# A change to a kernel

A Trainium2 kernel in raw Bass. Each change is traced through the code before it is run; then its result is given, and at the end why.

## The inputs

From the reference program:

~~~python
D_MODEL = 1024
BATCH = 1
SEQ = 2048
DEPTH = 1
HEAD_DIM = 64
N_HEADS_A = 8
N_KV_A = 2
N_HEADS_B = 8
D_A = N_HEADS_A * HEAD_DIM
D_KV_A = N_KV_A * HEAD_DIM
D_B = N_HEADS_B * HEAD_DIM
D_MIX = D_A + D_B
D_IN = D_A + 2 * D_KV_A + 3 * D_B
D_FF = 4 * D_MODEL
D_PLE = 256
GRID_W = 64
ROPE_THETA = 10000.0
ROPE_HALF = HEAD_DIM // 2
Q_BLOCK = 128
DILATED_PATTERNS = ((128, 1), (512, 4), (2048, 16))
N_BUCKETS = 32
MAX_DISTANCE = 1024
EPS = 1e-6
NEG_BIG = -1e30
kernel_name = "hymba_axial_gqa_dilated_swa_encoder_layer"
_drawn_inputs = setup_inputs
def setup_inputs(seed: int = 0) -> dict:
    key = jax.random.key(seed)
    ks = jax.random.split(key, 20)
    nrm = lambda k, shape, scale: jax.random.normal(k, shape, jnp.float32) * scale
    gain = lambda k, shape: 1.0 + 0.05 * jax.random.normal(k, shape, jnp.float32)
    return {
        "x": nrm(ks[0], (BATCH, SEQ, D_MODEL), 1.0),
        "p": nrm(ks[1], (DEPTH, BATCH, SEQ, D_PLE), 1.0),
        "w_in": nrm(ks[2], (DEPTH, D_MODEL, D_IN), D_MODEL ** -0.5),
        "g_attn_pre": gain(ks[3], (DEPTH, D_MODEL)),
        "g_q": gain(ks[4], (DEPTH, HEAD_DIM)),
        "g_k": gain(ks[5], (DEPTH, HEAD_DIM)),
        "g_out_a": gain(ks[6], (DEPTH, D_A)),
        "g_out_b": gain(ks[7], (DEPTH, D_B)),
        "w_out": nrm(ks[8], (DEPTH, D_MIX, D_MODEL), D_MIX ** -0.5),
        "g_attn_post": gain(ks[9], (DEPTH, D_MODEL)),
        "rel_bias": nrm(ks[10], (N_BUCKETS, N_HEADS_B), 0.5),
        "g_mlp_pre": gain(ks[11], (DEPTH, D_MODEL)),
        "w_ff1": nrm(ks[12], (DEPTH, D_MODEL, D_FF), D_MODEL ** -0.5),
        "w_ff2": nrm(ks[13], (DEPTH, D_FF, D_MODEL), D_FF ** -0.5),
        "g_mlp_post": gain(ks[14], (DEPTH, D_MODEL)),
        "g_ple": gain(ks[15], (DEPTH, D_MODEL)),
        "w_ple_gate": nrm(ks[16], (DEPTH, D_MODEL, D_MODEL), D_MODEL ** -0.5),
        "w_ple_proj": nrm(ks[17], (DEPTH, D_PLE, D_MODEL), D_PLE ** -0.5),
    }
def setup_inputs(seed=0):
    import zlib
    import numpy as np
    out = dict(_drawn_inputs(seed))
    spreads = {}
    factors = {'g_ple': 23.875}
    for name, (base, spread) in spreads.items():
        noise = np.random.default_rng([zlib.crc32(name.encode()), seed]).standard_normal(out[name].shape)
        drawn = base * np.exp(spread * noise) if base else spread * noise
        out[name] = __import__('jax').numpy.asarray(drawn.astype(out[name].dtype))
    for name, factor in factors.items():
        out[name] = (out[name] * factor).astype(out[name].dtype)
    return out
~~~

## The kernel

This version passes the check below. Parts that the changes do not touch are left out, as marked.

~~~python
import math
from contextlib import ExitStack
import numpy as np
import concourse.bass as bass
from concourse import mybir
from concourse.alu_op_type import AluOpType as ALU
F32 = mybir.dt.float32
F32R = mybir.dt.float32r
ACT = mybir.ActivationFunctionType
AXX = mybir.AxisListType.X
P = 128
D = 1024
# ... lines 13 to 16 left out
D_FF = 4096
KD = D // P
BT = 512
TT = BT // P
# ... lines 21 to 26 left out
BANK = 512
CH = 2048
NBIAS = 33
NRAW, NSPL = 3, 2
# ... lines 31 to 35 left out
PAIRS = ((0, 0), (0, 1), (1, 0))
# ... lines 37 to 88 left out
class FeedInputs:
    CW = 1024
# ... lines 91 to 100 left out
    def load_consts(self, sp, gates, gains):
        for i, g in enumerate(gates):
            sp.dma_start(self.gate_in[:, i, :], g).then_inc(self.const_in, 16)
        for i, g in enumerate(gains):
            sp.dma_start(self.g_row[:, i, :], row_broadcast(g)).then_inc(self.const_in, 16)
    def load_w(self, sp, chunks):
        for C, chunk in enumerate(chunks):
# ... lines 108 to 114 left out
def project_phase(nc, x, w_in, g_pre, g_q, g_k, rope, ident_d, rel_bias, onehot, scr, step, ident):
# ... lines 116 to 127 left out
    with ExitStack() as ctx:
# ... lines 129 to 144 left out
        w_sp = [k.sb(f"w_split{h}", [P, NSPL, CH], F32R) for h in range(2)]
# ... lines 146 to 157 left out
        acc, tp, bias_bank = bank[0:4], bank[4:6], bank[6:8]
# ... lines 159 to 164 left out
        tp_done, hi_done, lo_done = (k.sem(n) for n in ("tp_done", "hi_done", "lo_done"))
        w_in_dma = k.sems("w_dma", NRAW)
        w_hi, w_lo, w_used = k.sem("w_hi"), k.sem("w_lo"), k.sem("w_used")
        acc_done, evicted = k.sem("acc_done"), k.sem("evicted")
# ... lines 169 to 178 left out
        def _(sp):
# ... lines 180 to 232 left out
            for n, s in enumerate(w_in_dma):
# ... lines 234 to 236 left out
        def _(pool):
            pool.memset(zrow[:], 0.0).then_inc(pad_out, 1)
            pool.sem_inc(w_lo, NRAW)
            pool.sem_inc(w_used, 1)
# ... lines 241 to 249 left out
            with pool.Fori(0, NBLK // 2) as it:
                for c in range(2 * NCH):
# ... lines 252 to 256 left out
                    else:
                        pool.wait_ge(w_used, it * 8 + 4 * pu + [0, 3, 5, 7].index(prev) + 2)
                    pool.sem_inc(step, 1)
                    pool.tensor_scalar(w_sp[0][:, half, :], w_raw[:, slot, :], 1.0, 0.0, ALU.mult, ALU.add
                                       ).then_inc(w_hi, 1)
                    pool.wait_ge(w_hi, it * (2 * NCH) + c + 1)
                    pool.tensor_tensor(w_sp[1][:, half, :], w_raw[:, slot, :], w_sp[0][:, half, :].bitcast(F32),
                                       ALU.subtract).then_inc(w_lo, 1)
        @block.tensor
        def _(pe):
            def turn(nb, t):
                pe.wait_ge(xn_done, nb * TT + t + 1)
                for half in range(2):
                    if not (isinstance(nb, int) and t == 0):
                        pe.wait_ge(lo_done, (nb * TT + t) * 2 + half - 1)
                    for j in range(4):
                        kk = 4 * half + j
                        mm = pe.transpose(tp[half][:, j * P:(j + 1) * P], xn[:, t % 2, kk * P:(kk + 1) * P], ident[:])
                    mm.then_inc(tp_done, 1)
# ... lines 276 to 279 left out
            with pe.Fori(0, NBLK // 2) as it:
                for u in range(2):
                    b = it * 2 + u
                    for i in range(NCH):
# ... lines 284 to 290 left out
                        w = [h[:, c % NSPL, :].rearrange("p (k n) -> p k n", k=n_k) for h in w_sp]
                        for t in range(TT):
                            if i == 0:
                                pe.wait_ge(lo_done, b * (2 * TT) + 2 * t + 2)
                            if first:
                                pe.wait_ge(evicted, b * (NG * TT) + TT * g + t + 1)
                            for kk in range(n_k):
                                for q, (a, m) in enumerate(PAIRS):
                                    mm = pe.matmul(acc[t][:, 0:width], xT[u][a][:, k0 + kk, t * P:(t + 1) * P],
                                                   w[m][:, kk, :], start=first and kk == 0 and q == 0,
                                                   stop=last and kk == n_k - 1 and q == 2)
                            if last:
                                mm.then_inc(acc_done, 1)
                        if not last:
                            mm.then_inc(w_used, 1)
# ... lines 306 to 315 left out
        def _(act):
# ... lines 317 to 331 left out
            with act.Fori(0, NBLK // 2) as it:
                for u in range(2):
                    b = it * 2 + u
                    for i in range(NCH):
# ... lines 336 to 344 left out
                        if i == NCH - 1 or GROUP_OF[i + 1] != g:
                            for t in range(TT):
                                act.wait_ge(acc_done, b * (NG * TT) + TT * g + t + 1)
                                if g <= 1:
                                    n = (NHA, NKV)[g] * HD
                                    act.wait_ge(qs_free, b * (2 * TT) + TT * g + t + 1)
                                    act.activation((qs, ks)[g][:, t, :], acc[t][:, 0:n], ACT.Copy)
                                    act.wait_ge(sq_free, b * (2 * TT) + TT * g + t + 1)
                                    if g == 1:
                                        act.wait_ge(st_out[t], b * 64 + 16)
                                        act.activation(st[:, t, 0:P], acc[t][:, P:2 * P], ACT.Copy)
                                    act.activation(sq[:, t, 0:n], acc[t][:, 0:n], ACT.Square).then_inc(evicted, 1)
# ... lines 357 to 360 left out
                                else:
                                    m = g - 1
                                    act.wait_ge(st_out[t], b * 64 + 16 + 16 * m)
                                    act.activation(st[:, t, :], acc[t][:], ACT.Copy,
# ... lines 365 to 381 left out
        def _(ve):
# ... lines 383 to 393 left out
            def lo_part(nb, t, par):
                for half in range(2):
                    at = (slice(None), slice(4 * half, 4 * half + 4), slice(t * P, (t + 1) * P))
                    ve.wait_ge(hi_done, (nb * TT + t) * 2 + half + 1)
                    ve.tensor_tensor(xT[par][1][at], tp[half][:].rearrange("p (k n) -> p k n", k=4),
                                     xT[par][0][at].bitcast(F32), ALU.subtract).then_inc(lo_done, 1)
# ... lines 400 to 478 left out
def mixer_a_phase(nc, scr, step, ident, heads, w_ff2, w_late):
    NT = S // P
    G = NHA // NKV
    NC = 2 * G
    NR = 4
    with ExitStack() as ctx:
# ... lines 485 to 506 left out
        score = ctx.enter_context(nc.psum_tensor("mixa_score", [P, 4 * BANK], F32))
        turned = [ctx.enter_context(nc.psum_tensor(f"mixa_turned{i}", [P, BANK], F32)) for i in range(2)]
        out_acc = [ctx.enter_context(nc.psum_tensor(f"mixa_out_acc{i}", [P, BANK], F32)) for i in range(2)]
# ... lines 510 to 516 left out
        t_done, hi_done, lo_done, pv_done = (k.sem(n) for n in ("t_done", "hi_done", "lo_done", "pv_done"))
# ... lines 518 to 534 left out
        def _(sp):
# ... lines 536 to 582 left out
            def store_sums(n):
                sp.wait_ge(wt_done, n * 5 + 5)
                for i, at in enumerate((4, 5, 1, 0, 2)):
# ... lines 586 to 613 left out
        def _(pool):
# ... lines 615 to 619 left out
            pool.sem_inc(lo_done, 2)
# ... lines 621 to 698 left out
        def _(pe):
            def turn_queries(V, g, bank, first=False):
# ... lines 701 to 703 left out
                for h in range(G):
                    mm = pe.transpose(bank[:, h * P:(h + 1) * P], q_in[:, (G * g + h) * P:(G * g + h + 1) * P], ident[:])
                mm.then_inc(qt_done, 1)
            def scores(V, g, c):
# ... lines 708 to 712 left out
                for j in range(2):
                    kc = 2 * half + j
                    at = 2 * (c % 2) + j
                    for part in range(2):
                        mm = pe.matmul(score[:, at * BANK:(at + 1) * BANK], qT[g][:, h, :],
                                       kT[g][part][:, kc * BANK:(kc + 1) * BANK], start=part == 0, stop=part == 1)
                mm.then_inc(sc_done, 1)
            def values(U, g, s):
                half = s // (NT // 2)
                pe.wait_ge(lo_done, U * NT + s + 3)
# ... lines 723 to 726 left out
                for part in range(2):
                    mm = pe.matmul(out_acc[half][:], v_hl[:, s, g, :], pT[part][:, s % NR, :],
                                   start=s % (NT // 2) == 0 and part == 0,
                                   stop=s % (NT // 2) == NT // 2 - 1 and part == 1)
                mm.then_inc(pv_done, 1)
            def fold_out(count, half):
                pe.wait_ge(o_done, count)
                for h in range(G):
                    mm = pe.transpose(out_acc[half][:, h * P:(h + 1) * P], oT[:, half, h * P:(h + 1) * P], ident[:])
                mm.then_inc(fold_done, 1)
# ... lines 737 to 739 left out
            for n in range(2 * NT // 4):
# ... lines 741 to 745 left out
                for j in range(4):
                    mm = pe.transpose(turn_banks[n % 6][:, j * P:(j + 1) * P], k_raw[:, j0 + j, g * P:(g + 1) * P],
                                      ident[:])
                mm.then_inc(kt_done, 1)
# ... lines 750 to 757 left out
            with pe.Fori(0, NT) as it:
                for w in range(2):
                    U = it * 2 + w
                    for s in range(NT):
                        if s in (0, NT // 2):
                            pe.wait_ge(exp_done, U * NC + (G if s == 0 else NC))
                        pe.wait_ge(lo_done, U * NT + s + 1)
                        for h in range(G):
                            mm = pe.transpose(turned[s % 2][:, h * P:(h + 1) * P], prob[w][:, h, s * P:(s + 1) * P],
                                              ident[:])
                        mm.then_inc(t_done, 1)
# ... lines 769 to 784 left out
        def _(act):
# ... lines 786 to 814 left out
            with act.Fori(0, NT) as it:
                for w in range(2):
                    U = it * 2 + w
                    for s in range(NT):
# ... lines 819 to 823 left out
                        elif s % 2 == 0:
# ... lines 825 to 835 left out
        def _(ve):
# ... lines 837 to 863 left out
            with ve.Fori(0, NT) as it:
                for w in range(2):
                    U = it * 2 + w
                    for s in range(NT):
                        ve.wait_ge(hi_done, U * NT + s + 1)
                        ve.tensor_tensor(pT[1][:, s % NR, :], turned[s % 2][:], pT[0][:, s % NR, :].bitcast(F32),
                                         ALU.subtract).then_inc(lo_done, 1)
# ... lines 871 to 884 left out
def mixer_b_phase(nc, scr, step, ident, heads, feed, consts, chunks):
# ... lines 886 to 889 left out
    SLOTS = 4
    with ExitStack() as ctx:
# ... lines 892 to 908 left out
        score = [ctx.enter_context(nc.psum_tensor(f"mixb_score{i}", [P, 2 * BANK], F32)) for i in range(2)]
        turned = [ctx.enter_context(nc.psum_tensor(f"mixb_turned{i}", [P, BANK], F32)) for i in range(2)]
        out_acc = [ctx.enter_context(nc.psum_tensor(f"mixb_out_acc{i}", [P, BANK], F32)) for i in range(2)]
# ... lines 912 to 918 left out
        t_done, hi_done, lo_done, pv_done = (k.sem(n) for n in ("t_done", "hi_done", "lo_done", "pv_done"))
# ... lines 920 to 978 left out
        def _(pool):
# ... lines 980 to 992 left out
            def tables(par):
                near = t_near[:].rearrange("p (v n) -> p v n", v=7)
                for i, v in enumerate((0, 4)):
# ... lines 996 to 1061 left out
        def _(pe):
            def prepare(h, m):
# ... lines 1064 to 1069 left out
                for j in range(4):
                    mm = pe.transpose(pre_banks[m % (6 if first else 2)][:, j * P:(j + 1) * P],
                                      src[:, 4 * (m % 4) + j, :], ident[:])
                mm.then_inc(pre_done, 1)
            def scores(N, par, n):
# ... lines 1075 to 1093 left out
                for part in range(2):
                    t = kT[par][part][:, b * P:b * P + PAD]
                    ends = bass.AP(t.tensor, t.offset, [[SW, P], [SUB, RES], [P + PAD, 2], [1, PAD]])
                    mm = pe.matmul(sc[:, at:at + P], q, ends, start=part == 0, stop=part == 1)
                mm.then_inc(sc_done, 1)
            def turn(N, n):
                pe.wait_ge(exp_done, N + 1)
                for half in range(2):
                    if not (isinstance(N, int) and N == 0):
                        pe.wait_ge(lo_done, N * 2 + half - 1)
                    for j in range(0 if half else first_tile(n), 4):
                        c = 4 * half + j
                        mm = pe.transpose(turned[half][:, j * P:(j + 1) * P], prob[:, n % SLOTS, c * P:(c + 1) * P],
                                          ident[:])
                    mm.then_inc(t_done, 1)
            def values(N, h, par, n):
# ... lines 1110 to 1113 left out
                pe.wait_ge(lo_done, N * 2 + 2)
# ... lines 1115 to 1117 left out
                for c, vt in enumerate(tiles, c0):
                    mm = pe.matmul(out_acc[n % 2][:, 0:2 * P], v_hl[par][:, vt, :],
                                   pT[:, n % 2, c, :, :].rearrange("p h n -> p (h n)"), start=c == c0, stop=c == NK - 1)
                mm.then_inc(pv_done, 1)
            def fold_out(count, n):
                pe.wait_ge(o_done, count)
                for part in range(2):
                    mm = pe.transpose(out_acc[n % 2][:, part * P:(part + 1) * P], oT[:, n % 2, part * P:(part + 1) * P],
                                      ident[:])
                mm.then_inc(fold_done, 1)
# ... lines 1128 to 1200 left out
        def _(ve):
# ... lines 1202 to 1215 left out
            def add_bias(N, par, n):
# ... lines 1217 to 1225 left out
                for i, (a, z, table) in enumerate(parts):
# ... lines 1227 to 1230 left out
            def turned_lo(N, n):
                for half in range(2):
# ... lines 1233 to 1235 left out
                    ve.tensor_tensor(at[:, :, 1, :], turned[half][:, j * P:].rearrange("p (c n) -> p c n", n=P),
                                     at[:, :, 0, :].bitcast(F32), ALU.subtract).then_inc(lo_done, 1)
# ... lines 1238 to 1270 left out
def feed_phase(nc, x, w_ff2, w_tail, pT_d, scr, out, step, ident, feed):
    CW, NR4 = feed.CW, feed.NR4
    NF = 8
    GROUPS = D_FF // (NF * P)
    NP = 7
    HALF = BT // 2
    FF = [c for g in range(GROUPS) for c in
          [("f", g, j) for j in range(NF)] + [("m", g, n, q) for n in range(NP) for q in range(2)]]
# ... lines 1279 to 1282 left out
    ADDS = [(n, t, area, sign) for n in range(NP) for t in range(2) for area, sign in GOES_TO[n]]
    NA = len(ADDS)
    read_by = lambda n, t: max(i for i, a in enumerate(ADDS) if a[:2] == (n, t)) + 1
    same = lambda i: [k for k, a in enumerate(ADDS) if a[1:3] == ADDS[i][1:3]]
    before = lambda i: max([k for k in same(i) if k < i], default=max(same(i)) - NA)
# ... lines 1288 to 1297 left out
    NFF, NG1, NG3, NCHB = len(FF), len(G1), len(G3), len(FF) + len(G1) + len(G3)
# ... lines 1299 to 1305 left out
    with ExitStack() as ctx:
# ... lines 1307 to 1316 left out
        comb = k.sb("comb", [P, 2, NP, 4, HALF], F32R)
        w_raw = k.sb("w_raw", [P, NR4, CW])
        w_sp = feed.w_first + [k.sb(f"w_split{i}", [P, 2, CW], F32R) for i in range(2, NSPL4)]
# ... lines 1320 to 1323 left out
        acc, tp, fb = bank[0:4], bank[4:6], bank[6:8]
        w_dma, out_dma = feed.w_dma, feed.out_dma
        w_hi, w_lo, w_used = k.sem("w_hi"), k.sem("w_lo"), k.sem("w_used")
# ... lines 1327 to 1329 left out
        xn_done, tp_done, hi_done, lo_done = (k.sem(n) for n in ("xn_done", "tp_done", "hi_done", "lo_done"))
        acc_done, ev_act, ev_dve = k.sem("acc_done"), k.sem("ev_act"), k.sem("ev_dve")
# ... lines 1332 to 1339 left out
        zT = [flat(h, 3, 7).rearrange("p (k n) -> p k n", k=KD) for h in range(2)]
# ... lines 1341 to 1343 left out
        mixed = lambda h, m: comb[:, h, 2:NP, m, :]
# ... lines 1345 to 1348 left out
        turn_at = lambda b: 8 + 12 * b
        acc_at = lambda b: 8 + 72 * b
        act_at = lambda b: 8 + 16 * b
        dve_at = lambda b: NA * GROUPS * b
        comb_at = lambda b, g: NCOMB * (1 + GROUPS * b + g)
        step_at = lambda b, g, m: 4 * GROUPS * b + 4 * g + m + 1
# ... lines 1355 to 1364 left out
        def _(sp):
            def load_y(b, row, t):
                if t > 0:
                    sp.wait_ge(xn_done, turn_at(b) + t)
# ... lines 1369 to 1386 left out
            def load_split(C, j, slot):
                if not (isinstance(C, int) and C < NSPL4):
                    sp.wait_ge(w_used, C - NSPL4 + 2)
                sp.dma_start(w_sp[slot][:].bitcast(F32), scr["wG"][j]).then_inc(w_dma[slot], 16)
# ... lines 1391 to 1404 left out
            def body(b, u, end=False):
                row = ((b + 1) % NBLK) * BT
                for i in range(NR4, NFF + NG3 if end else NCHB + NR4):
                    if i < NFF:
                        load_w(b * NFF + i, i, (u * NCHB + i) % NR4)
                    elif i < NCHB:
                        load_split(b * NCHB + (NG1 + i), NG1 + END_AT[i - NFF] if end else i - NFF, (u * NCHB + i) % NR4)
                    else:
                        load_next(b, u, i)
                    if i in LOAD_Y and not end:
                        load_y(b, row, LOAD_Y[i])
                    if i == P_LOAD:
                        if end:
                            sp.wait_ge(p_lo, b + 1)
                        else:
                            sp.wait_ge(xn_done, turn_at(b) + 4)
# ... lines 1421 to 1424 left out
                    if end:
                        continue
                    t = i - (NFF + 7)
# ... lines 1428 to 1430 left out
                    if 1 <= t <= TT:
                        sp.wait_ge(xn_done, turn_at(b) + 4 + t)
# ... lines 1433 to 1446 left out
        def _(pool):
# ... lines 1448 to 1451 left out
            def split(C, slot, nth):
                pool.wait_ge(w_dma[slot], nth * 16)
                pool.wait_ge(w_used, C - NSPL4 + 2)
                pool.sem_inc(step, 1)
                pool.tensor_scalar(w_sp[slot][:, 0, :], w_raw[:, slot, :], 1.0, 0.0, ALU.mult, ALU.add).then_inc(w_hi, 1)
            def low(slot):
                pool.tensor_tensor(w_sp[slot][:, 1, :], w_raw[:, slot, :], w_sp[slot][:, 0, :].bitcast(F32),
                                   ALU.subtract).then_inc(w_lo, 1)
            OWN = NF * GROUPS
            def two_blocks(it):
                for u in range(2):
                    own, ff = 0, 0
                    for i in range(NFF):
                        at = u * NCHB + i
                        slot = at % NR4
                        if FF[i][0] == "m":
                            ff += 1
                            pool.wait_ge(w_hi_ff, it * (4 * NP * GROUPS) + (u * 2 * NP * GROUPS + ff))
                            low(slot)
                        else:
                            own += 1
                            split(it * (2 * NCHB) + (NG1 + at), slot, it * (2 * NCHB // NR4) + (NG1 + at) // NR4 + 1)
                            pool.wait_ge(w_hi, it * (2 * OWN) + (u * OWN + own))
                            low(slot)
            with pool.Fori(0, NBLK // 2 - 1) as it:
                two_blocks(it)
            two_blocks(NBLK // 2 - 1)
        @block.tensor
        def _(pe):
            def turn(i, t):
                pe.wait_ge(xn_done, i + 1)
                for half in range(2):
                    if not (isinstance(i, int) and i == 0):
                        pe.wait_ge(lo_done, i * 2 + half - 1)
                    for j in range(4):
                        kk = 4 * half + j
                        mm = pe.transpose(tp[half][:, j * P:(j + 1) * P], xn[:, t % 2, kk * P:(kk + 1) * P], ident[:])
                    mm.then_inc(tp_done, 1)
            def chunk(C, slot, ready, kind, b, what, xs, end=False):
                pe.wait_ge(*ready)
                first_of_chunk = [True]
                def product(dst, lhs, rhs, start, stop):
                    mm = pe.matmul(dst, lhs, rhs, start=start, stop=stop)
                    if first_of_chunk[0]:
                        mm.then_inc(w_used, 1)
                        first_of_chunk[0] = False
                    return mm
                if kind == "f":
                    g, j = what[0], what[1]
                    if g == 0 and j < 2:
                        pe.wait_ge(prod_done, b * 8 + j + 1)
                    else:
                        pe.wait_ge(f_relu, f_at(b) + (NF * g + j - 1))
                    w = [w_sp[slot][:, h, :].rearrange("p (k n) -> p k n", k=KD) for h in range(2)]
                    for kk in range(KD):
                        for q, (a, m) in enumerate(PAIRS):
                            mm = product(fb[j % 2][:], w[a][:, kk, :], xs[m][:, kk, :],
                                         kk == 0 and q == 0, kk == KD - 1 and q == 2)
                    mm.then_inc(f_done, 1)
                    return
                if kind == "m":
                    g, n, pair = what
                    w = [w_sp[slot][:, h, :].rearrange("p (k n) -> p k n", k=2) for h in range(2)]
                    if pair == 0 and n < 3:
                        pe.wait_ge(c_lo, comb_at(b, g) + ((A_AT(3), P_OF(3), S_OF(3))[n] + 1))
                    for t in range(2):
                        if pair == 0 and g == 0 and n < 2:
                            pe.wait_ge(ev_act, act_at(b) + (2 * n + t - 3))
                        elif pair == 0:
                            pe.wait_ge(ev_dve, dve_at(b) + (NA * (g if n > 1 else g - 1) + read_by((n - 2) % NP if n else NP - 1, t)))
                        for kk in range(2):
                            for q, (a, m) in enumerate(PAIRS):
                                mm = product(acc[2 * (n % 2) + t][:], comb[:, a, n, 2 * pair + kk, t * P:(t + 1) * P],
                                             w[m][:, kk, :], pair == 0 and kk == 0 and q == 0,
                                             pair == 1 and kk == 1 and q == 2)
                        if pair == 1:
                            mm.then_inc(acc_done, 1)
                    return
                g, n, pair = what
                w = [w_sp[slot][:, h, :].rearrange("p (k n) -> p k n", k=2) for h in range(2)]
                src = {"ple": pT}.get(kind, xs)
                freed = lambda t: dve_at(b) + (NA * (GROUPS - 1) + read_by(NP - 1 - t // 2, t % 2))
                first, last = pair == 0, pair == 3 or kind == "ple"
                for t in range(TT):
                    dst = fb[t % 2][:] if kind == "ple" else acc[t][:]
                    if kind == "ple" and end:
                        if n == 0 and t >= 2:
                            pe.wait_ge(ple_kept, t - 1)
                        elif n == 1 and t < 2:
                            pe.wait_ge(ple_kept, t + 3)
                        elif n == 1:
                            pe.wait_ge(prod_done, b * 8 + (t + 5))
                    elif kind == "ple":
                        if not (n == 0 and t < 2):
                            pe.wait_ge(prod_done, b * 8 + (4 * n + t + 1))
                    elif first:
                        if kind == "g1" and n == 0:
                            if b is not None:
# ... lines 1550 to 1557 stand in the diff
                        for q, (a, m) in enumerate(PAIRS):
                            mm = product(dst, src[a][:, 2 * pair + kk, t * P:(t + 1) * P], w[m][:, kk, :],
                                         first and kk == 0 and q == 0, last and kk == 1 and q == 2)
                    if last:
                        mm.then_inc(ple_done if kind == "ple" else acc_done, 1)
            for t in range(TT):
                turn(t, t)
            pe.wait_ge(lo_done, 2 * TT)
            for C, c in enumerate(G1):
# ... lines 1567 to 1572 stand in the diff
                split_in = lambda i: (w_dma[slot(i)], landed(b, u, i))
                pe.wait_ge(lo_done, turn_at(b) * 2)
                for i, c in enumerate(FF):
                    chunk(C + i, slot(i), (w_lo, b * NFF + i + 1), c[0], b, c[1:], xT)
                    if i in TURN_Y and not end:
                        turn(turn_at(b) + TURN_Y[i], TURN_Y[i])
                if end:
                    pe.wait_ge(p_lo, b + 2)
                    for i, c in enumerate(G3_END):
# ... lines 1582 to 1588 stand in the diff
                for i, c in enumerate(G1):
                    chunk(C + (NFF + i), slot(NFF + i), split_in(NFF + i), c[0], b, c[1:], xT)
                    if i in TURN_Z:
                        turn(turn_at(b) + (4 + TURN_Z[i]), TURN_Z[i])
                pe.wait_ge(lo_done, turn_at(b) * 2 + 16)
                pe.wait_ge(p_lo, b + 2)
                for i, c in enumerate(G3):
                    at = NFF + NG1 + i
                    chunk(C + at, slot(at), split_in(at), c[0], b, c[1:], zT)
                    if i in TURN_X:
                        turn(turn_at(b) + (8 + TURN_X[i]), TURN_X[i])
            blocks(pe, body)
        @block.scalar
        def _(act):
            def root(i, slot, parts):
                act.wait_ge(rec_done, i + 1)
                act.activation(rstd[:, slot, 0:parts], rec[:, slot, 0:parts], ACT.Sqrt).then_inc(rt_done, 1)
            def kept(q):
                act.wait_ge(ple_done, (NBLK - 1) * 8 + q + 1)
                act.activation(kept_at(q), fb[q % 2][:], ACT.Copy).then_inc(ple_kept, 1)
            def norms(at, h0, sums_read, between=None):
                def square(n):
                    place, t = SQUARES[n]
                    if place == 1:
                        act.wait_ge(*sums_read(t))
                    else:
                        act.wait_ge(h_done, h0 + (t + 1))
                    if n > 0:
                        act.wait_ge(sq_done, at + n)
                    act.activation(junk[:], (total if place == 1 else res)[:, t, :], ACT.Square,
                                   accum_out=ssq[:, TT + n, 0:1]).then_inc(sq_done, 1)
                for what, n in (("s", 0), ("s", 1), ("r", 0), ("r", 1), ("s", 2), ("s", 3), ("r", 2), ("s", 4), ("r", 3),
                                ("s", 5), ("r", 4), ("r", 5), ("s", 6), ("s", 7), ("r", 6), ("r", 7)):
                    if what == "s":
                        square(n)
                    else:
                        root(at + n, TT + n, 1)
                        if between is not None and n < TT:
                            between(n)
            def y_norm(i, t, loaded, src):
                act.wait_ge(*loaded)
                for part in range(2):
                    at = slice(part * D_AB, (part + 1) * D_AB)
                    ins = act.activation(junk[:, at], src[:, at], ACT.Square, accum_out=ssq[:, t % 4, part:part + 1])
                ins.then_inc(sq_done, 1)
                root(i, t % 4, 2)
            def turned_hi(i, t, gain, dst):
                for half in range(2):
                    act.wait_ge(tp_done, i * 2 + half + 1)
                    for j in range(4):
                        kk = 4 * half + j
                        ins = act.activation(dst[0][:, kk, t * P:(t + 1) * P], tp[half][:, j * P:(j + 1) * P], ACT.Copy,
                                             scale=gate_in[:, gain, kk:kk + 1])
                    ins.then_inc(hi_done, 1)
            def to_total(count, n, t):
                act.wait_ge(acc_done, count)
                act.activation(total[:, t, n * BANK:(n + 1) * BANK], acc[t][:], ACT.Copy).then_inc(ev_act, 1)
            for t in range(TT + 1):
                if t < TT:
                    y_norm(t, t, (out_dma[t], 32), total[:, t, :])
                if t > 0:
                    turned_hi(t - 1, t - 1, 0, xT)
            for n in range(2):
                for t in range(TT):
                    to_total(4 * n + t + 1, n, t)
            norms(4, 0, lambda t: (ev_act, 4 + t + 1))
            for t in range(TT):
                turned_hi(TT + t, t, 1, xT)
            def body(b, u, end=False):
                def weight_hi(i):
                    C, slot = b * NCHB + (NG1 + i), (u * NCHB + i) % NR4
                    act.wait_ge(w_dma[slot], landed(b, u, i))
                    act.wait_ge(w_used, C - NSPL4 + 2)
                    act.activation(w_sp[slot][:, 0, :], w_raw[:, slot, :], ACT.Copy).then_inc(w_hi_ff, 1)
                def mixed_hi(g, m):
                    act.wait_ge(s_step, step_at(b, g, m))
                    act.activation(mixed(0, m), sums[:], ACT.Copy).then_inc(c_hi, 1)
                def hidden_hi(g, j):
                    m, half = j // 2, j % 2
                    F = f_at(b) + (NF * g + j)
# ... lines 1669 to 1677 left out
                for i, c in enumerate(FF):
                    if i + 3 < NFF and FF[i + 3][0] == "m":
# ... lines 1680 to 1684 left out
                    elif c[2:] == (0, 0):
                        mixed_hi(c[1], 3)
                    if i in NORM_Y and not end:
                        t = NORM_Y[i]
                        y_norm(norm_at(b) + t, t, (y_dma, b * 144 + 32 * (t + 1)), y_in)
                    if i in TURN_Y and not end:
                        t = TURN_Y[i]
                        turned_hi(turn_at(b) + t, t, 0, xT)
                    if i == P_AT:
                        act.wait_ge(y_dma, b * 144 + (16 if end else 32 * TT + 16))
                        act.wait_ge(acc_done, acc_at(b) + (2 * NP * (GROUPS - 1) + 2))
                        act.activation(flat(0, 0, 1), y_in[:], ACT.Copy).then_inc(p_hi, 1)
                def gates(n):
                    for t in range(TT):
                        q = 4 * n + t
                        act.wait_ge(acc_done, acc_at(b) + ((56 if end else 64) + q + 1))
                        if n == 1:
                            act.wait_ge(prod_done, b * 8 + (t + 3))
                        act.activation(rl[:, t, :], acc[t][:], ACT.Sigmoid).then_inc(ev_act, 1)
                z_hi = lambda t: turned_hi(turn_at(b) + ((0 if end else 4) + t), t, 2, zT)
                x_hi = lambda t: turned_hi(turn_at(b) + (8 + t), t, 1, xT)
                norms(norm_at(b) + (0 if end else 4), h_at(b), lambda t: (ev_dve, dve_at(b) + (NA * GROUPS - 4 + t + 1)),
                      kept if end else None)
                if end:
# ... lines 1709 to 1730 left out
        def _(ve):
# ... lines 1732 to 1745 left out
            def turned_lo(i, t, gain, dst):
                for half in range(2):
                    ve.wait_ge(hi_done, i * 2 + half + 1)
                    for j in range(4):
                        kk = 4 * half + j
                        at = (slice(None), kk, slice(t * P, (t + 1) * P))
                        ins = ve.scalar_tensor_tensor(out=dst[1][at], in0=tp[half][:, j * P:(j + 1) * P],
                                                      scalar=gate_in[:, gain, kk:kk + 1], in1=dst[0][at].bitcast(F32),
                                                      op0=ALU.mult, op1=ALU.subtract)
                    ins.then_inc(lo_done, 1)
# ... lines 1756 to 1784 left out
            def body(b, u, end=False):
# ... lines 1786 to 1800 left out
                def gathered(g, n):
                    for i, (of, t, (h, cols), sign) in enumerate(ADDS):
                        if of != n:
                            continue
                        at = total[:, 2 * h + t, cols * BANK:(cols + 1) * BANK]
                        ve.wait_ge(acc_done, acc_at(b) + (2 * (NP * g + n) + t + 1))
                        if g == 0 and before(i) < 0:
                            if n == 0:
                                ve.wait_ge(out_dma[2 * h + t], b * 16 + 32)
                            ve.tensor_scalar(at, acc[2 * (n % 2) + t][:], 1.0, 0.0, ALU.mult, ALU.add).then_inc(ev_dve, 1)
                            continue
                        ve.wait_ge(ev_dve, dve_at(b) + (NA * g + before(i) + 1))
                        ve.tensor_tensor(at, at, acc[2 * (n % 2) + t][:], ALU.add if sign > 0 else ALU.subtract
                                         ).then_inc(ev_dve, 1)
                for i, c in enumerate(FF):
# ... lines 1816 to 1829 left out
                    if i in NORM_Y and not end:
                        t = NORM_Y[i]
                        inverse(norm_at(b) + t, t, 2, D_AB)
                        normed(norm_at(b) + t, t, turn_at(b) + t, t, y_in[:], 2)
                    if i in TURN_Y and not end:
                        t = TURN_Y[i]
                        turned_lo(turn_at(b) + t, t, 0, xT)
# ... lines 1837 to 1840 left out
                z_at = turn_at(b) + (0 if end else 4)
                z_lo = lambda t: turned_lo(z_at + t, t, 2, zT)
                x_lo = lambda t: turned_lo(turn_at(b) + (8 + t), t, 1, xT)
                residuals(norm_at(b) + (0 if end else 4), h_at(b), 1, z_at, None, z_lo)
                z_lo(2)
                z_lo(3)
                def outputs(n):
                    for t in range(TT):
                        q = 4 * n + t
                        ve.wait_ge(ev_act, act_at(b) + ((0 if end else 8) + q + 1))
                        if end and n == 0:
# ... lines 1852 to 1857 left out
                        if n == 0 and not end:
                            ve.wait_ge(h2_in[t], b * 16 + 16)
                        at = (slice(None), t, slice(n * BANK, (n + 1) * BANK))
                        ve.tensor_tensor(total[at], fs[:, t % 2, :], (res if end else total)[at], ALU.add
                                         ).then_inc(o_done, 1)
                if end:
# ... lines 1864 to 1866 left out
                residuals(norm_at(b) + 12, h_at(b) + 4, 0, turn_at(b) + 8, b * 16 + 32, x_lo)
# ... lines 1868 to 1872 left out
def chunked(w, half_k, width):
    kk, n = w.shape[0] // P, w.shape[1] // width
    a = w.reshape(kk // half_k, half_k, P, n, width).transpose(3, 0, 2, 1, 4)
# ... lines 1876 to 1887 left out
def bias_constants():
# ... lines 1889 to 1891 left out
    for v, diff in enumerate((-3, -2, -1, None, 1, 2, 3, 0)):
        if diff is None:
            continue
# ... lines 1895 to 1968 left out
~~~

## The check

Each version is built for the chip and then run in the instruction-level simulator with its race detector on. The run must end, and the outputs must be finite and agree with the reference within bounds. A version can fail by a data race, a semaphore race, a deadlock, NaN or inf, wrong values, a read of memory that it has not written, or a refusal by the build. The simulator fills memory that was never written with NaN and refuses most reads of bytes that still belong to an earlier tile.

## Change 1, to the kernel above

~~~diff
--- before.py
+++ after.py
@@ -1550,8 +1550,6 @@
                                 pe.wait_ge(ev_dve, freed(t))
                         elif kind == "g1":
                             pe.wait_ge(ev_act, t + 1 if b is None else act_at(b) + (t + 1))
-                        elif end and n == 0:
-                            pe.wait_ge(ev_dve, freed(t))
                         else:
                             pe.wait_ge(ev_act, act_at(b) + ((-4 if end else 4) + 4 * n + t + 1))
                     for kk in range(2):
@@ -1567,6 +1565,19 @@
                 chunk(C, C % NSPL4, (w_dma[C % NSPL4], 16 * (C // NSPL4 + 1)), c[0], None, c[1:], xT)
             for t in range(TT):
                 turn(TT + t, t)
+            def last_gate(b, t, slots, loaded):
+                pe.wait_ge(ev_dve, dve_at(b) + (NA * (GROUPS - 1) + read_by(NP - 1 - t // 2, t % 2)))
+                for pair in range(4):
+                    if t == 0:
+                        pe.wait_ge(*loaded[pair])
+                    w = [w_sp[slots[pair]][:, h, :].rearrange("p (k n) -> p k n", k=2) for h in range(2)]
+                    for kk in range(2):
+                        for q, (a, m) in enumerate(PAIRS):
+                            mm = pe.matmul(acc[t][:], zT[a][:, 2 * pair + kk, t * P:(t + 1) * P], w[m][:, kk, :],
+                                           start=pair == 0 and kk == 0 and q == 0, stop=pair == 3 and kk == 1 and q == 2)
+                            if t == TT - 1 and kk == 0 and q == 0:
+                                mm.then_inc(w_used, 1)
+                mm.then_inc(acc_done, 1)
             def body(b, u, end=False):
                 C = b * NCHB + NG1
                 slot = lambda i: (u * NCHB + i) % NSPL4
@@ -1582,7 +1593,11 @@
                         if i == 1:
                             for t in range(TT):
                                 turn(turn_at(b) + t, t)
-                            pe.wait_ge(lo_done, turn_at(b) * 2 + 8)
+                                pe.wait_ge(lo_done, turn_at(b) * 2 + 2 * t + 2)
+                                last_gate(b, t, [slot(NFF + 1 + pair) for pair in range(4)],
+                                          [split_in(NFF + 1 + pair) for pair in range(4)])
+                        if 1 <= i <= 4:
+                            continue
                         chunk(C + (NFF + i), slot(NFF + i), split_in(NFF + i), c[0], b, c[1:], zT, True)
                     return
                 pe.wait_ge(lo_done, turn_at(b) * 2 + 8)
~~~

### Trace

1. The diff, hunk by hunk.
- Hunk 1 deletes from `chunk` the branch `elif end and n == 0: pe.wait_ge(ev_dve, freed(t))`, a wait on `ev_dve` before a gate's first matmul into `acc[t]`.
- Hunk 2 adds `last_gate(b, t, slots, loaded)`: an `ev_dve` wait, the four pairs of one token tile into `acc[t]`, the `w_dma` waits at t = 0, `w_used` increments at t = 3, and one `acc_done`.
- Hunk 3 calls it in the end body, tile by tile after each `turn`, with the `lo_done` wait split per tile, and skips chunks i = 1 to 4 of `G3_END`.

2. The removed wait. It guarded `acc[t]` at n = 0 with `freed(t)`. `last_gate` opens with `dve_at(b) + (NA * (GROUPS - 1) + read_by(NP - 1 - t // 2, t % 2))`, the same expression. The remaining gate chunks in the end body have n = 1 and fall to `ev_act` at `act_at(b) + (-4 + 4 + t + 1)`, as before. This closes.

3. Which chunks are skipped? `G3_END` is not printed. Its order is constrained by `ple` at n = 1, t = 2, which waits for a product that needs the n = 1 gate, so the gates precede that chunk. Before the change, the turns of zT stood at i = 1, after chunk 0. The order ple 0, gate 0 (four chunks), gate 1 (four), ple 1 fits, and chunks 1 to 4 are then the n = 0 gate, which `last_gate` computes.

4. `acc_done`. Each `last_gate` call increments it once on its final matmul, four in all, in t order. ACT waits at `acc_at(b) + (56 + q + 1)`, with q = t at n = 0. Matmuls complete in program order, as the Trainium skill's TensorE page states, so the counts agree.

5. zT readiness. For t = 0 the wait is `turn_at(b) * 2 + 2`, and for t = 3 it is `+ 8`. `turned_lo` increments `lo_done` twice per tile, and `last_gate` reads only columns `t * P:(t + 1) * P` of tile t. That range has been written by then. The transposes go to `tp`, a different pair of banks from `acc`, so the accumulation group of `acc[t]` is not disturbed.

6. Operands. Slices `zT[a][:, 2 * pair + kk, ...]` and `w[m][:, kk, :]` are the ones `chunk` used. `start` is set only at pair 0, and `stop` at pair 3. The result in `acc[t]` is one full sum over 8 k-tiles.

7. Weight slots: how many are there? The Pool code puts chunk `at` in `at % NR4` and PE reads `(u * NCHB + i) % NSPL4`, so the two counts must agree. NFF is 4 groups of 8 + 14 = 88. The G1 chunks are 2 column halves of 4 pairs = 8. G3 is 8 gate chunks and 2 `ple` chunks = 10. So NCHB = 106.

8. Continuing. `it * (2 * NCHB // NR4)` needs 212 divisible by NR4 for the slots to line up between trips: 1, 2, 4, 53 and larger. `w_sp = feed.w_first + [... for i in range(2, NSPL4)]` starts its additions at slot 2. Each split slot is 2 * 1024 * 4 = 8 KiB per partition, so 53 slots would need 424 KiB, beyond the 224 KiB that the Trainium skill's SBUF page gives. That leaves at most 4, and the argument below also holds for 2.

9. When may a slot be reloaded? `load_split` runs `sp.wait_ge(w_used, C - NSPL4 + 2)`. In `chunk`, the first matmul of each chunk gives `mm.then_inc(w_used, 1)`, so after chunk C has begun the count is C + 1. The wait for C therefore asks that chunk C − 3 has begun, which proves chunk C − 4 finished. Could an unseen initial increment shift this? It would release the slot of chunk C − 4 while that chunk still multiplied, which the passing version cannot have, so the count starts at 0.

10. Numbers for the last block: b = 3, so the base is 3 * 106 + 8 = 326. Chunk i = 88 (`ple`, n = 0) is C = 414. The four pairs are C = 415, 416, 417 and 418. With u = 1, slot(88) = 194 % 4 = 2, and the pairs take 3, 0, 1 and 2. Pair 3 reuses the slot of the `ple` chunk.
- Load of C = 415 waits for 413, of 416 for 414, of 417 for 415. After the `ple` chunk begins the count is 415, so all three pass.
- Load of C = 418 waits for 418 − 4 + 2 = 416.

11. Who brings `w_used` to 416? Before the change, the first matmul of C = 415 did. Now `if t == TT - 1 and kk == 0 and q == 0: mm.then_inc(w_used, 1)` gives nothing for t = 0, 1, 2. In the call with t = 0, PE passes pairs 0, 1 and 2, then reaches `pe.wait_ge(*loaded[3])`, which asks for the landing of C = 418 on `w_dma[2]`.

12. Can that wait be met from an earlier load? `landed(b, u, i)` is not printed, but its value for i = 92 is unchanged, and it must count the fresh load, since slot 2 still held the `ple` weights. Could another instruction raise `w_used`? In the printed feed phase only `chunk` and `last_gate` do, and PE is stopped inside the latter. SP waits for 416 while the count is 415, and PE waits for SP's DMA. The two are in a cycle with no other way out.

13. Semantics of the late increments, had PE reached t = 3: pair p's increment follows the last use of pair p − 1, so overwriting would be safe. The order is right, but the timing needs a fifth slot.

14. Forecast. Accumulation, banks and zT ordering hold on the printed lines. The fault met first, on every schedule, is the circular wait in the last block: the fourth gate chunk cannot load until `w_used` reaches 416, and the increment that reaches it stands behind the wait for that load. A deadlock is expected.

Verdict before the run: it deadlocks (chance of passing: 4 in 100).

### Result

The version deadlocked.

~~~text
DeadlockException: Deadlock detected!
simulate(): machine quiescent with 37 timeline(s) still parked — deadlock:
  core 0 I-10595: parked on SemWait { wait: SyncWait { sync_type: semaphore, id: 216, ant_name: Some("feed_w_used"), wait_mode: sem_ge_imm, wait_value: Some(416), wait_reg: None }, receive_overhead_ns: 0 }
  core 0 I-20551: parked on SemWait { wait: SyncWait { sync_type: semaphore, id: 185, ant_name: Some("feed_w_dma2"), wait_mode: sem_ge_imm, wait_value: Some(1680), wait_reg: None }, receive_overhead_ns: 29 }
  core 0 I-23509: parked on SemWait { wait: SyncWait { sync_type: semaphore, id: 235, ant_name: Some("feed_tp_done"), wait_mode: sem_ge_imm, wait_value: Some(91), wait_reg: None }, receive_overhead_ns: 8 }
[cut]
~~~

## Trying a fix

Steps 10 to 12 found it: I-10595 waits for `feed_w_used` 416 before loading C = 418; I-20551 waits for `feed_w_dma2` 1680, that load's landing. Pair 0's increment must come at t = 0, after the `ple` chunk; pairs 1 to 3 must keep theirs at the last tile.

~~~diff
--- before.py
+++ after.py
@@ -1576,5 +1576,5 @@
                             mm = pe.matmul(acc[t][:], zT[a][:, 2 * pair + kk, t * P:(t + 1) * P], w[m][:, kk, :],
                                            start=pair == 0 and kk == 0 and q == 0, stop=pair == 3 and kk == 1 and q == 2)
-                            if t == TT - 1 and kk == 0 and q == 0:
+                            if t == (TT - 1 if pair else 0) and kk == 0 and q == 0:
                                 mm.then_inc(w_used, 1)
                 mm.then_inc(acc_done, 1)
~~~

Count 416 now follows the `ple` chunk's last matmul and precedes `loaded[3]`, so C = 418 can load. Count 417, which releases pair 0's slot to C = 419, still follows pair 0's last use at t = 3; counts 418 and 419 likewise. The total stays four and no space is added. The remaining risk is an ordering fault in the newly reached tiles, through left-out ACT or DVE lines, but their waits keep their counts and order. Chance of passing: 90 in 100.

The patched version passed the check.

The run confirms that the load of C = 418 can now be met and that four split slots are enough; the patched version was not run on a chip. The patch cures the fault, since the count is given once the slot is truly free. It gives up no part of the change and adds no wait. The forecast's remark on ScalarE and VectorE rested on left-out lines; the pass bears it out for this check.

## Why change 1 failed

The rule comes from `sp.wait_ge(w_used, C - NSPL4 + 2)`: a slot is reloaded once the chunk after its last user has begun, so that chunk must give its count, at a matmul after the slot's last use, before PE waits for the reload. Before the change, `chunk` took one pair at a time through all tiles and counted at its first matmul, ahead of any later load's wait. The cycle is in the program itself, so a chip would hang too; not run.

The trace in hindsight. The forecast was right, and steps 10 to 12 decided it. Step 3 inferred the order in the unprinted `G3_END`, step 7 the lengths of G1 and G3, step 8 a slot count of at most 4, and step 12 the value of `landed`; the message agrees with the chunk numbering and with 4 slots, since 1680 is 16 × 105 and 418 // 4 + 1 = 105. Step 9's claim that `w_used` has no unseen initial increment fits the parked wait. Step 13 says that the timing needs a fifth slot. That holds only while pair 0's count stays at t = 3: the patched version passes with the same slots. The accumulation, bank and `zT` points in steps 4 to 6 rest on the code, and the patched version keeps those lines.

To carry over. When a loop over weight chunks is turned inside out so that all chunks must be resident at once, count the slots against the release semaphore: check that each load's wait can be met by increments that do not stand behind a wait on that load.
